# Semaphore thresholds at start-up and in the feed-forward loop: x load signalling, the peeled first weight fetch and split, and two ScalarE waits

A Trainium2 kernel in raw Bass, reviewed for correctness before it was run.

## The reference

~~~python
import math
import jax, jax.numpy as jnp
from jax import lax
import numpy as np
D_MODEL = 1024
BATCH = 1
SEQ = 512
DEPTH = 2
HEAD_DIM = 64
ROPE_THETA = 500000.0
NORM_EPS = 1e-6
Q_BLOCK = 128
A_HEADS = 4
A_Q_DIM = A_HEADS * 2 * HEAD_DIM
A_K_DIM = A_HEADS * 2 * HEAD_DIM
A_V_DIM = A_HEADS * 2 * HEAD_DIM
B_HEADS = 8
B_Q_DIM = B_HEADS * HEAD_DIM
B_KV_DIM = HEAD_DIM
IDX_HEADS = 4
IDX_DIM = 32
IDX_Q_DIM = IDX_HEADS * IDX_DIM
IDX_TOPK_MAX = 256
C_HEADS = 8
C_DIM = C_HEADS * HEAD_DIM
MOBA_BLOCK = 256
MOBA_TOPK = 3
MOBA_Q_CHUNK = 64
N_BRANCH = 3
BRANCH_WIDTH = 512
GATE_DIM = N_BRANCH * D_MODEL
IN_SPLIT = (A_Q_DIM, A_K_DIM, A_V_DIM,
            B_Q_DIM, B_KV_DIM, B_KV_DIM, IDX_Q_DIM, IDX_DIM, IDX_HEADS,
            C_DIM, C_DIM, C_DIM,
            GATE_DIM)
D_IN = (A_Q_DIM + A_K_DIM + A_V_DIM + B_Q_DIM + 2 * B_KV_DIM + IDX_Q_DIM + IDX_DIM
        + IDX_HEADS + 3 * C_DIM + GATE_DIM)
D_FF = -(-8 * D_MODEL // (3 * 256)) * 256
kernel_name = "hybrid_diff_dsa_moba_gated_block"
def rms_norm(x, g):
    xf = x.astype(jnp.float32)
    y = xf * lax.rsqrt(jnp.mean(xf * xf, axis=-1, keepdims=True) + NORM_EPS)
    return (y * g.astype(jnp.float32)).astype(x.dtype)
def partial_rope(x, positions):
    rot = x.shape[-1] // 4
    half = rot // 2
    inv = jnp.power(ROPE_THETA, -jnp.arange(half, dtype=jnp.float32) * 2.0 / rot)
    ang = positions.astype(jnp.float32)[:, :, None] * inv
    cos = jnp.cos(ang)[:, :, None, :].astype(x.dtype)
    sin = jnp.sin(ang)[:, :, None, :].astype(x.dtype)
    x1, x2, rest = x[..., :half], x[..., half:rot], x[..., rot:]
    return jnp.concatenate([x1 * cos - x2 * sin, x2 * cos + x1 * sin, rest], axis=-1)
def diff_attention(q, k, v, lam, subln_g, lam_init):
    B, S, H, _, d = q.shape
    nq = S // Q_BLOCK
    qb = q.reshape(B, nq, Q_BLOCK, H, 2, d).swapaxes(0, 1)
    kpos = jnp.arange(S)
    scale = d ** -0.5
    def one_block(args):
        i, qi = args
        qpos = i * Q_BLOCK + jnp.arange(Q_BLOCK)
        logits = jnp.einsum('bqhcd,bkhcd->bhcqk', qi, k,
                            preferred_element_type=jnp.float32) * scale
        causal = kpos[None, :] <= qpos[:, None]
        logits = jnp.where(causal, logits, -jnp.inf)
        p = jax.nn.softmax(logits, axis=-1)
        attn = p[:, :, 0] - lam * p[:, :, 1]
        return jnp.einsum('bhqk,bkhe->bqhe', attn.astype(v.dtype), v)
    out = lax.map(one_block, (jnp.arange(nq), qb))
    out = out.swapaxes(0, 1).reshape(B, S, H, 2 * d)
    out = rms_norm(out, subln_g) * (1.0 - lam_init)
    return out.reshape(B, S, H * 2 * d)
def dsa_attention(q, k, v, iq, ik, iw, topk):
    B, S, H, d = q.shape
    nq = S // Q_BLOCK
    kpos = jnp.arange(S)
    scale = d ** -0.5
    gather = jax.vmap(lambda t, i: t[i])
    qb = q.reshape(B, nq, Q_BLOCK, H, d).swapaxes(0, 1)
    iqb = iq.reshape(B, nq, Q_BLOCK, IDX_HEADS, IDX_DIM).swapaxes(0, 1)
    iwb = iw.reshape(B, nq, Q_BLOCK, IDX_HEADS).swapaxes(0, 1)
    def one_block(args):
        i, qi, iqi, iwi = args
        qpos = i * Q_BLOCK + jnp.arange(Q_BLOCK)
        rel = jax.nn.relu(jnp.einsum('bqhe,bke->bqhk', iqi, ik,
                                     preferred_element_type=jnp.float32))
        score = jnp.einsum('bqh,bqhk->bqk', iwi.astype(jnp.float32), rel)
        score = jnp.where((kpos[None, :] <= qpos[:, None])[None], score, -jnp.inf)
        _, idx = lax.top_k(score, topk)
        valid = idx <= qpos[None, :, None]
        k_sel = gather(k, idx)
        v_sel = gather(v, idx)
        logits = jnp.einsum('bqhd,bqkd->bhqk', qi, k_sel,
                            preferred_element_type=jnp.float32) * scale
        logits = jnp.where(valid[:, None], logits, -jnp.inf)
        p = jax.nn.softmax(logits, axis=-1)
        return jnp.einsum('bhqk,bqkd->bqhd', p.astype(v.dtype), v_sel)
    out = lax.map(one_block, (jnp.arange(nq), qb, iqb, iwb))
    return out.swapaxes(0, 1).reshape(B, S, H * d)
def moba_attention(q, k, v):
    B, S, H, d = q.shape
    nb = -(-S // MOBA_BLOCK)
    pad = nb * MOBA_BLOCK - S
    def to_blocks(t):
        t = jnp.pad(t, ((0, 0), (0, pad), (0, 0), (0, 0)))
        return t.reshape(B, nb, MOBA_BLOCK, H, d).transpose(0, 3, 1, 2, 4)
    kb, vb = to_blocks(k), to_blocks(v)
    kmean = jnp.mean(kb.astype(jnp.float32), axis=3)
    ntop = min(MOBA_TOPK, nb - 1)
    nc = S // MOBA_Q_CHUNK
    qc_all = q.reshape(B, nc, MOBA_Q_CHUNK, H, d).swapaxes(0, 1)
    scale = d ** -0.5
    blk_ids = jnp.arange(nb)
    gather = jax.vmap(jax.vmap(lambda t, i: t[i]))
    def one_chunk(args):
        c, qc = args
        qpos = c * MOBA_Q_CHUNK + jnp.arange(MOBA_Q_CHUNK)
        own = (c * MOBA_Q_CHUNK) // MOBA_BLOCK
        k_own = lax.dynamic_index_in_dim(kb, own, axis=2, keepdims=False)
        v_own = lax.dynamic_index_in_dim(vb, own, axis=2, keepdims=False)
        kpos_own = own * MOBA_BLOCK + jnp.arange(MOBA_BLOCK)
        lo = jnp.einsum('bqhd,bhkd->bhqk', qc, k_own,
                        preferred_element_type=jnp.float32) * scale
        lo = jnp.where(kpos_own[None, :] <= qpos[:, None], lo, -jnp.inf)
        if ntop == 0:
            p = jax.nn.softmax(lo, axis=-1)
            return jnp.einsum('bhqk,bhkd->bqhd', p.astype(v.dtype), v_own)
        gate = jnp.einsum('bqhd,bhnd->bhqn', qc.astype(jnp.float32), kmean)
        gate = jnp.where(blk_ids < own, gate, -jnp.inf)
        _, idx = lax.top_k(gate, ntop)
        valid = idx < own
        k_sel = gather(kb, idx)
        v_sel = gather(vb, idx)
        lp = jnp.einsum('bqhd,bhqnkd->bhqnk', qc, k_sel,
                        preferred_element_type=jnp.float32) * scale
        lp = jnp.where(valid[..., None], lp, -jnp.inf)
        lp = lp.reshape(B, H, MOBA_Q_CHUNK, ntop * MOBA_BLOCK)
        p = jax.nn.softmax(jnp.concatenate([lo, lp], axis=-1), axis=-1)
        po = p[..., :MOBA_BLOCK].astype(v.dtype)
        pp = p[..., MOBA_BLOCK:].reshape(B, H, MOBA_Q_CHUNK, ntop, MOBA_BLOCK).astype(v.dtype)
        return (jnp.einsum('bhqk,bhkd->bqhd', po, v_own)
                + jnp.einsum('bhqnk,bhqnkd->bqhd', pp, v_sel))
    out = lax.map(one_chunk, (jnp.arange(nc), qc_all))
    return out.swapaxes(0, 1).reshape(B, S, H * d)
def hybrid_mixer(h, positions, w_in, w_branch, w_out, lq1, lk1, lq2, lk2, subln_g, lam_init):
    B, S, _ = h.shape
    proj = jnp.einsum('bsd,de->bse', h, w_in)
    offsets = [int(o) for o in np.cumsum(IN_SPLIT)[:-1]]
    (a_q, a_k, a_v, b_q, b_k, b_v, i_q, i_k, i_w,
     c_q, c_k, c_v, gates) = jnp.split(proj, offsets, axis=-1)
    a_q = partial_rope(a_q.reshape(B, S, 2 * A_HEADS, HEAD_DIM), positions)
    a_k = partial_rope(a_k.reshape(B, S, 2 * A_HEADS, HEAD_DIM), positions)
    a_q = a_q.reshape(B, S, A_HEADS, 2, HEAD_DIM)
    a_k = a_k.reshape(B, S, A_HEADS, 2, HEAD_DIM)
    a_v = a_v.reshape(B, S, A_HEADS, 2 * HEAD_DIM)
    lam = (jnp.exp(jnp.sum(lq1.astype(jnp.float32) * lk1.astype(jnp.float32)))
           - jnp.exp(jnp.sum(lq2.astype(jnp.float32) * lk2.astype(jnp.float32)))
           + lam_init)
    y_a = diff_attention(a_q, a_k, a_v, lam, subln_g, lam_init)
    topk = min(IDX_TOPK_MAX, S // 4)
    b_q = partial_rope(b_q.reshape(B, S, B_HEADS, HEAD_DIM), positions)
    b_k = partial_rope(b_k.reshape(B, S, 1, HEAD_DIM), positions)[:, :, 0]
    i_q = partial_rope(i_q.reshape(B, S, IDX_HEADS, IDX_DIM), positions)
    i_k = partial_rope(i_k.reshape(B, S, 1, IDX_DIM), positions)[:, :, 0]
    y_b = dsa_attention(b_q, b_k, b_v, i_q, i_k, i_w, topk)
    c_q = partial_rope(c_q.reshape(B, S, C_HEADS, HEAD_DIM), positions)
    c_k = partial_rope(c_k.reshape(B, S, C_HEADS, HEAD_DIM), positions)
    c_v = c_v.reshape(B, S, C_HEADS, HEAD_DIM)
    y_c = moba_attention(c_q, c_k, c_v)
    g = jax.nn.sigmoid(gates.reshape(B, S, N_BRANCH, D_MODEL))
    ys = jnp.stack([y_a, y_b, y_c], axis=2)
    branches = jnp.einsum('bsnw,nwd->bsnd', ys, w_branch)
    merged = jnp.sum(g * branches, axis=2)
    return jnp.einsum('bsd,de->bse', merged, w_out)
def swiglu(h, w_ffn_in, w_ffn_out):
    gu = jnp.einsum('bsd,df->bsf', h, w_ffn_in)
    gt, up = jnp.split(gu, 2, axis=-1)
    return jnp.einsum('bsf,fd->bsd', jax.nn.silu(gt) * up, w_ffn_out)
def setup_inputs(seed: int = 0) -> dict:
    key = jax.random.key(seed)
    ks = jax.random.split(key, 14)
    f32 = jnp.float32
    x = jax.random.normal(ks[0], (BATCH, SEQ, D_MODEL), f32)
    offset = jax.random.randint(ks[1], (BATCH, 1), 0, 1024, dtype=jnp.int32)
    positions = (offset + jnp.arange(SEQ, dtype=jnp.int32)[None, :]).astype(jnp.int32)
    w_in = jax.random.normal(ks[2], (DEPTH, D_MODEL, D_IN), f32) * D_MODEL ** -0.5
    w_branch = jax.random.normal(ks[3], (DEPTH, N_BRANCH, BRANCH_WIDTH, D_MODEL), f32) * BRANCH_WIDTH ** -0.5
    w_out = jax.random.normal(ks[4], (DEPTH, D_MODEL, D_MODEL), f32) * D_MODEL ** -0.5
    lambda_q1 = jax.random.normal(ks[5], (DEPTH, HEAD_DIM), f32) * 0.1
    lambda_k1 = jax.random.normal(ks[6], (DEPTH, HEAD_DIM), f32) * 0.1
    lambda_q2 = jax.random.normal(ks[7], (DEPTH, HEAD_DIM), f32) * 0.1
    lambda_k2 = jax.random.normal(ks[8], (DEPTH, HEAD_DIM), f32) * 0.1
    subln_g = 1.0 + 0.02 * jax.random.normal(ks[9], (DEPTH, 2 * HEAD_DIM), f32)
    norm_g = 1.0 + 0.02 * jax.random.normal(ks[10], (DEPTH, 4, D_MODEL), f32)
    w_ffn_in = jax.random.normal(ks[11], (DEPTH, D_MODEL, 2 * D_FF), f32) * D_MODEL ** -0.5
    w_ffn_out = jax.random.normal(ks[12], (DEPTH, D_FF, D_MODEL), f32) * D_FF ** -0.5
    return {"x": x, "positions": positions, "w_in": w_in, "w_branch": w_branch,
            "w_out": w_out, "lambda_q1": lambda_q1, "lambda_k1": lambda_k1,
            "lambda_q2": lambda_q2, "lambda_k2": lambda_k2, "subln_g": subln_g,
            "norm_g": norm_g, "w_ffn_in": w_ffn_in, "w_ffn_out": w_ffn_out}
def reference(x, positions, w_in, w_branch, w_out, lambda_q1, lambda_k1, lambda_q2,
              lambda_k2, subln_g, norm_g, w_ffn_in, w_ffn_out):
    for l in range(DEPTH):
        lam_init = 0.8 - 0.6 * math.exp(-0.3 * l)
        h = rms_norm(x, norm_g[l, 0])
        m = hybrid_mixer(h, positions, w_in[l], w_branch[l], w_out[l], lambda_q1[l],
                         lambda_k1[l], lambda_q2[l], lambda_k2[l], subln_g[l], lam_init)
        x = x + rms_norm(m, norm_g[l, 1])
        h = rms_norm(x, norm_g[l, 2])
        x = x + rms_norm(swiglu(h, w_ffn_in[l], w_ffn_out[l]), norm_g[l, 3])
    return x
_drawn_inputs = setup_inputs
def setup_inputs(seed=0):
    import zlib
    import numpy as np
    out = dict(_drawn_inputs(seed))
    spreads = {}
    factors = {}
    for name, (base, spread) in spreads.items():
        noise = np.random.default_rng([zlib.crc32(name.encode()), seed]).standard_normal(out[name].shape)
        drawn = base * np.exp(spread * noise) if base else spread * noise
        out[name] = __import__('jax').numpy.asarray(drawn.astype(out[name].dtype))
    for name, factor in factors.items():
        out[name] = (out[name] * factor).astype(out[name].dtype)
    return out
~~~

## The kernel before

This version passed the check below.

Parts that the change does not touch are left out, as marked.

~~~python
import math
from contextlib import ExitStack
import numpy as np
import concourse.bass as bass
from concourse import mybir
from concourse.alu_op_type import AluOpType as ALU
P = 128
DEPTH, SEQ, D = 2, 512, 1024
KD = D // P
NT = SEQ // P
HD = 64
NPAIR = 4
WIDTH = 512
KW = WIDTH // P
FF = 2816
KF = FF // P
TOPK = min(256, SEQ // 4)
EPS = 1e-6
SCALE = HD ** -0.5
GCOLS = 2048
ARENA_KIB = 89
BIG = 1e30
TAKEN = -3e38
G_QKV = (0, 12, 23)
G_GATE = (6, 17, 29)
G_OUT = 35
G_FIN = 39
G_FOUT = 61
NG = 72
T_QKV = (0, 28, 52)
T_GATE = (12, 36, 64)
T_FIN = 80
NTILE = 124
RING = 4
TILES_OF = dict([(g, 2) for b in (0, 2) for g in range(G_QKV[b], G_QKV[b] + 6)]
                + list(zip(range(G_QKV[1], G_QKV[1] + 5), (2, 2, 2, 1, 1)))
                + [(G_GATE[b] + 3 * half + i, (2, 2, 4)[i]) for b in range(3) for half in range(2) for i in range(3)]
                + [(g, 2) for g in range(G_FIN, G_FOUT)])
TILE_DONE, NACC = [], 0
for _g in sorted(TILES_OF):
    for _i in range(TILES_OF[_g]):
        if _i == TILES_OF[_g] - 1:
            TILE_DONE.append(("group", _g))
        else:
            NACC += 1
            TILE_DONE.append(("tile", NACC))
ACC_FIN = TILE_DONE[T_FIN][1]
assert len(TILE_DONE) == NTILE
Y_DONE = ([("tile", m // 2 + 1) if m % 2 == 0 else ("group", G_OUT + m // 2) for m in range(KD)],
          [("tile", KD // 2 + m + 1) if m < KD - 1 else ("group", NG - 1) for m in range(KD)])
NY = KD // 2 + KD - 1
ROPE_AT = (0, 8, 15)
NROPE = 23
UNITS = NPAIR * NT
NU = 3 * UNITS
NBC = 2 * UNITS
C_INV64, C_SGN64, C_INV32, C_SGN32, NCONST = 0, 1, 2, 3, 4
def lam_init(layer):
    return 0.8 - 0.6 * math.exp(-0.3 * layer)
def two_pi_parts():
    left, parts = 2 * math.pi, []
    for _ in range(3):
        step = 2.0 ** (math.floor(math.log2(left)) - 7)
        parts.append(math.floor(left / step) * step)
        left -= parts[-1]
    return parts + [left]
def trunk(nc, x_in, pos_in, w_in, lam_in, subg_in, g_in, const_in, out):
    f32, f32r, bf16, i32 = mybir.dt.float32, mybir.dt.float32r, mybir.dt.bfloat16, mybir.dt.int32
    ACT = mybir.ActivationFunctionType
    X = mybir.AxisListType.X
    ctx = ExitStack()
    with ctx:
        def sb(name, shape, dt=f32):
            return ctx.enter_context(nc.sbuf_tensor(name, shape, dt))
        def sem(name):
            return ctx.enter_context(nc.semaphore(name))
        x = sb("x", [P, KD, SEQ])
        hhi = sb("hhi", [P, KD, SEQ], f32r)
        hlo = sb("hlo", [P, KD, SEQ], f32r)
        raw = [sb(f"raw{s}", [P, GCOLS]) for s in range(2)]
        whi = [sb(f"whi{s}", [P, GCOLS], f32r) for s in range(2)]
        wlo = [sb(f"wlo{s}", [P, GCOLS], f32r) for s in range(2)]
        cos64, sin64, cos32, sin32 = (sb(n, [P, SEQ]) for n in ("cos64", "sin64", "cos32", "sin32"))
        tmp = [sb(f"tmp{i}", [P, SEQ]) for i in range(3)]
# ... lines 85 to 90 left out
        eps = sb("eps", [P, 1])
        g_all = sb("g_all", [P, DEPTH, 4 * KD])
        g_cur = sb("g_cur", [P, 4 * KD])
        subg_all = sb("subg_all", [P, DEPTH, P])
        subg = sb("subg", [P, P])
        lam_s = sb("lam_s", [P, DEPTH, 2])
        neglam_all = sb("neglam_all", [P, DEPTH])
        neglam = sb("neglam", [P, 1])
        negmax = sb("negmax", [P, UNITS, 2])
# ... lines 100 to 110 left out
        def at(name, kib, shape, dt=f32):
            return nc.alloc_sbuf_tensor_at(name, shape, dt, offset=arena_at + kib * 1024)
        lam_v = at("lam_v", 0, [P, DEPTH * 4, HD])
        q = at("q", 0, [P, NPAIR, SEQ])
        k = at("k", 8, [P, NPAIR, SEQ])
# ... lines 116 to 118 left out
        bvw = at("bvw", 28, [P, NT, P])
        maskb = at("maskb", 30, [P, NT - 1, SEQ], bf16)
        score = at("score", 33, [P, SEQ])
        term = at("term", 35, [P, SEQ])
        ytok = at("ytok", 37, [P, UNITS, P])
        prob = [at(f"prob{i}", 45 + 4 * i, [P, 2, SEQ]) for i in range(3)]
        pt = [at(f"pt{i}", 57 + 4 * i, [P, 2, NT, P]) for i in range(2)]
        yhi = at("yhi", 45, [P, KW, SEQ], f32r)
        ylo = at("ylo", 53, [P, KW, SEQ], f32r)
        gate = at("gate", 65, [P, RING, SEQ])
        merged = at("merged", 73, [P, KD, SEQ])
        mhi = at("mhi", 0, [P, KD, SEQ], f32r)
        mlo = at("mlo", 16, [P, KD, SEQ], f32r)
        rs = at("rs", 65, [P, SEQ])
        res = [at(f"res{i}", 67 + 2 * i, [P, SEQ]) for i in range(2)]
        ahi = at("ahi", 0, [P, KF, SEQ], f32r)
        alo = at("alo", 44, [P, KF, SEQ], f32r)
        ps = ctx.enter_context(nc.psum_tensor("ps", [P, 8, SEQ], f32))
        x_loaded, small_loaded, stored = sem("x_loaded"), sem("small_loaded"), sem("stored")
        consts_made, lam_dots_ready, prelude_exp = sem("consts_made"), sem("lam_dots_ready"), sem("prelude_exp")
        angle_ready, sin_done = sem("angle_ready"), sem("sin_done")
        raw_full = [sem(f"raw_full{s}") for s in range(2)]
        whi_ready = [sem(f"whi_ready{s}") for s in range(2)]
        w_ready = [sem(f"w_ready{s}") for s in range(2)]
        group_done = [sem(f"group_done{s}") for s in range(2)]
        acc_ready = sem("acc_ready")
        acc_free = [sem(f"acc_free{b}") for b in range(RING)]
        sq_ready, sq_used, std_ready = sem("sq_ready"), sem("sq_used"), sem("std_ready")
        pre_ready, hhi_ready, h_ready, x_ready = sem("pre_ready"), sem("hhi_ready"), sem("h_ready"), sem("x_ready")
        y_ready, y0_copied = sem("y_ready"), sem("y0_copied")
        rope_ready = sem("rope_ready")
        idx_ready, idx_used, mask_ready = sem("idx_ready"), sem("idx_used"), sem("mask_ready")
        s_ready, max_ready, exp_ready, diff_ready = sem("s_ready"), sem("max_ready"), sem("exp_ready"), sem("diff_ready")
        t_ready, pt0_ready, pt1_ready = sem("t_ready"), sem("pt0_ready"), sem("pt1_ready")
        o_ready, ytok_ready, ysq_ready, ystd_ready = sem("o_ready"), sem("ytok_ready"), sem("ysq_ready"), sem("ystd_ready")
        ynorm_ready, yt_ready, yhi_ready, y_split = sem("ynorm_ready"), sem("yt_ready"), sem("yhi_ready"), sem("y_split")
        m_split = sem("m_split")
        act_split = sem("act_split")
        def units():
            for u in range(UNITS):
                yield u, u // NT, u % NT, (u % NT + 1) * P
        block = ctx.enter_context(nc.Block())
        @block.sync
        def _(sp):
            sp.dma_start(const[:], const_in).then_inc(small_loaded, 16)
            sp.dma_start(tmp[0][:].bitcast(i32), pos_in.to_broadcast([P, SEQ])).then_inc(small_loaded, 16)
            sp.dma_start(x[:], x_in).then_inc(x_loaded, 16)
            sp.dma_start(g_all[:], g_in).then_inc(small_loaded, 16)
            sp.dma_start(subg_all[:].rearrange("p l n -> p (l n)"), subg_in.to_broadcast([P, DEPTH * P])).then_inc(small_loaded, 16)
            sp.dma_start(lam_v[:].rearrange("p l n -> p (l n)"), lam_in.to_broadcast([P, DEPTH * 4 * HD])).then_inc(small_loaded, 16)
            with sp.Fori(0, DEPTH * NG // 2) as j:
                for s in range(2):
                    sp.wait_ge(w_ready[s], j)
                    sp.dma_start(raw[s][:], w_in[bass.ds(j * 2 + s, 1), :, :].rearrange("g p n -> (g p) n")).then_inc(raw_full[s], 16)
            for c in range(KD):
                sp.wait_ge(x_ready, DEPTH * 2 * KD - KD + c + 1)
                sp.dma_start(out[:, c, :], x[:, c, :]).then_inc(stored, 16)
            sp.wait_ge(stored, 16 * KD)
        @block.gpsimd
        def _(pool):
            for t in (ident, identb, causal, causalb):
                pool.memset(t[:], 0.0).then_inc(consts_made, 1)
            pool.memset(ones[:], 1.0).then_inc(consts_made, 1)
            pool.memset(eps[:], EPS).then_inc(consts_made, 1)
            pool.wait_ge(consts_made, 6)
            for t in (ident, identb):
                pool.affine_select(out=t[:], in_=t[:], compare_op=ALU.not_equal, fill=1.0, base=0,
                                   pattern=[[-1, P]], channel_multiplier=1).then_inc(consts_made, 1)
            for t in (causal, causalb):
                pool.affine_select(out=t[:], in_=t[:], compare_op=ALU.is_ge, fill=-BIG, base=0,
                                   pattern=[[-1, P]], channel_multiplier=1).then_inc(consts_made, 1)
            passed = pool.alloc_register("passed")
            now = pool.alloc_register("now")
            pool.reg_mov(passed, 0)
            with pool.Fori(16, 16 * (DEPTH * NG // 2) + 16, 16) as loaded:
                pool.reg_add(now, passed, 1)
                for s in range(2):
                    pool.wait_ge(raw_full[s], 16)
                    pool.wait_ge(raw_full[s], loaded)
                    pool.wait_ge(group_done[s], passed)
                    pool.tensor_copy(whi[s][:], raw[s][:]).then_inc(whi_ready[s], 1)
                    pool.wait_ge(whi_ready[s], now)
                    pool.tensor_tensor(wlo[s][:], raw[s][:], whi[s][:].bitcast(f32), ALU.subtract).then_inc(w_ready[s], 1)
                pool.reg_add(passed, passed, 1)
        @block.tensor
        def _(pe):
            pe.wait_ge(consts_made, 10)
            def group_wait(l, g):
                pe.wait_ge(w_ready[g % 2], l * (NG // 2) + g // 2 + 1)
            def bank_wait(l, t):
                if t >= RING:
                    pe.wait_ge(acc_free[t % RING], l * (NTILE // RING) + t // RING)
            def product(dst, terms, rhs):
                rhi, rlo = rhs
                n = len(terms)
                for i, (wh, wl, c) in enumerate(terms):
                    pe.matmul(dst, wh, rhi(c), start=(i == 0), stop=False)
                    pe.matmul(dst, wh, rlo(c), start=False, stop=False)
                    last = pe.matmul(dst, wl, rhi(c), start=False, stop=(i == n - 1))
                return last
            def cols(s, kk, width, c0, n):
                o = kk * width + c0
                return whi[s][:, o:o + n], wlo[s][:, o:o + n]
            h = (lambda c: hhi[:, c, :], lambda c: hlo[:, c, :])
            y = (lambda c: yhi[:, c, :], lambda c: ylo[:, c, :])
            m_ = (lambda c: mhi[:, c, :], lambda c: mlo[:, c, :])
            def feature_tiles(l, g, t, n=2, nk=KD, width=256, rhs=h):
                group_wait(l, g)
                for i in range(n):
                    bank_wait(l, t + i)
                    last = product(ps[:, (t + i) % RING, :],
                                   [(*cols(g % 2, kk, width, i * P, P), kk) for kk in range(nk)], rhs)
                    last.then_inc(group_done[g % 2] if i == n - 1 else acc_ready, 1)
            def token_tiles(l, g, t, ntile, per, width):
                group_wait(l, g)
                s = g % 2
                for i in range(ntile):
                    bank_wait(l, t + i)
                    for j in range(per):
                        tt = i * per + j
                        dst = ps[:, (t + i) % RING, j * width:(j + 1) * width]
                        for kk in range(KD):
                            hh, hl = (a[:, kk, tt * P:(tt + 1) * P] for a in (hhi, hlo))
                            wh, wl = (a[s][:, kk * 256:kk * 256 + width] for a in (whi, wlo))
                            pe.matmul(dst, hh, wh, start=(kk == 0), stop=False)
                            pe.matmul(dst, hh, wl, start=False, stop=False)
                            last = pe.matmul(dst, hl, wh, start=False, stop=(kk == KD - 1))
                    last.then_inc(group_done[s] if i == ntile - 1 else acc_ready, 1)
            def statistic(l, n):
                for c in range(KD):
# ... lines 249 to 262 left out
            def logits(l, b, u, p, i, w):
# ... lines 264 to 268 left out
                for c in range(2):
                    r = slice(HD * c, HD * c + HD)
                    kt = k[r, 0 if b == 1 else p, 0:w]
                    bank = 2 * (u % 2) + c
                    pe.matmul(ps[:, bank, 0:w], q[r, p, i * P:(i + 1) * P], kt, start=True, stop=False)
                    if b == 1 and i >= 1:
                        mm = pe.matmul(ps[:, bank, 0:w], identb[:], maskb[:, i - 1, 0:w], start=False, stop=True)
                    else:
                        mm = pe.matmul(ps[:, bank, i * P:w], identb[:], causalb[:], start=False, stop=True)
                mm.then_inc(s_ready, 1)
            def pt_bank(b, u, c):
                return 4 + (u % 2 if b == 0 else c)
            def transposes(l, b, u, p, i, w):
                n = l * NU + b * UNITS + u
                if b == 0:
                    pe.wait_ge(diff_ready, l * UNITS + u + 1)
                    if u >= 2:
                        pe.wait_ge(pt0_ready, n - 1)
                else:
                    pe.wait_ge(exp_ready, n + 1)
                    if u >= 1:
# ... lines 290 to 309 left out
            def attention(l, b):
                pe.wait_ge(rope_ready, l * NROPE + (ROPE_AT + (NROPE,))[b + 1])
                for bank in range(RING):
                    pe.wait_ge(acc_free[bank], l * (NTILE // RING) + T_GATE[b] // RING)
                every = list(units())
                for n in range(UNITS + 3):
# ... lines 316 to 332 left out
            def gates_and_branch(l, b):
                for half in range(2):
# ... lines 335 to 339 left out
                    feature_tiles(l, g + 2, t + 4, n=4, nk=KW, width=512, rhs=y)
            with pe.Fori(0, DEPTH) as l:
                statistic(l, 0)
                pe.wait_ge(h_ready, l * 2 * KD + KD)
                for b in range(3):
# ... lines 345 to 348 left out
                    if b == 1:
                        feature_tiles(l, g + 3, t + 6, n=1)
                        token_tiles(l, g + 4, t + 7, 1, NT, P)
                        indexer(l)
                    else:
                        feature_tiles(l, g + 3, t + 6)
                        token_tiles(l, g + 4, t + 8, 2, 2, 256)
# ... lines 356 to 358 left out
                    gates_and_branch(l, b)
                for bank in range(RING):
                    pe.wait_ge(acc_free[bank], l * (NTILE // RING) + T_FIN // RING)
                pe.wait_ge(m_split, l * KD + KD)
                for g in range(4):
                    group_wait(l, G_OUT + g)
                    s = (G_OUT + g) % 2
                    for i in range(2):
                        last = product(ps[:, 2 * g + i, :], [(*cols(s, kk, 256, i * P, P), kk) for kk in range(KD)], m_)
                        last.then_inc(group_done[s] if i else y_ready, 1)
                statistic(l, 1)
                statistic(l, 2)
                with pe.Fori(0, KF // 2) as j:
                    pe.wait_ge(h_ready, l * 2 * KD + 2 * KD)
                    for i in range(2):
                        g = G_FIN + i
                        s = g % 2
                        pe.wait_ge(w_ready[s], l * (NG // 2) + j + (g // 2 + 1))
                        for a in range(2):
                            bank = (2 * i + a) % RING
                            pe.wait_ge(acc_free[bank], l * (NTILE // RING) + j + T_FIN // RING)
                            last = product(ps[:, bank, :], [(*cols(s, kk, 256, a * P, P), kk) for kk in range(KD)], h)
                            last.then_inc(group_done[s] if a else acc_ready, 1)
                for bank in range(RING):
                    pe.wait_ge(acc_free[bank], l * (NTILE // RING) + NTILE // RING)
                def ffn_out(s, rhs, first, final):
                    for m in range(KD):
# ... lines 386 to 391 left out
                        if m == KD - 1:
                            last.then_inc(group_done[s], 1)
                        elif final:
                            last.then_inc(y_ready, 1)
                def act_static(k0):
                    return lambda kk: (ahi[:, k0 + kk, :], alo[:, k0 + kk, :])
                group_wait(l, G_FOUT)
                pe.wait_ge(act_split, l * KF + KF)
                ffn_out(G_FOUT % 2, act_static(0), True, False)
                with pe.Fori(0, 4) as j:
                    for i in range(2):
                        g = G_FOUT + 1 + i
                        pe.wait_ge(w_ready[g % 2], l * (NG // 2) + j + (g // 2 + 1))
                        ffn_out(g % 2, lambda kk: tuple(a[:, bass.ds(j * 4 + (2 + 2 * i + kk), 1), :].rearrange("p a n -> p (a n)")
                                                        for a in (ahi, alo)), False, False)
                for i in range(2):
                    g = G_FOUT + 9 + i
                    group_wait(l, g)
                    ffn_out(g % 2, act_static(KF - 4 + 2 * i), False, i == 1)
                statistic(l, 3)
        @block.scalar
        def _(act):
            act.wait_ge(consts_made, 10)
            act.wait_ge(lam_dots_ready, 1)
            act.activation(lam_s[:], lam_s[:], ACT.Exp).then_inc(prelude_exp, 1)
            for i, (dst, sgn) in enumerate(((cos64, None), (sin64, C_SGN64), (cos32, None), (sin32, C_SGN32))):
                act.wait_ge(angle_ready, i + 1)
                scale = 1.0 if sgn is None else const[:, sgn:sgn + 1]
                act.activation(dst[:], dst[:], ACT.Sin, scale=scale).then_inc(sin_done, 1)
            act.wait_ge(x_loaded, 16)
            def square(l, n, c, src):
                at_ = l * 4 * KD + n * KD + c
                if c >= 3:
                    act.wait_ge(sq_used, at_ - 2)
                act.activation(tmp[c % 3][:], src, ACT.Square).then_inc(sq_ready, 1)
            def deviation(l, n):
                act.wait_ge(sq_used, l * 4 * KD + (n + 1) * KD)
                act.activation(tmp[0][:], ps[:, 0, :], ACT.Sqrt, scale=1.0 / D, bias=eps[:]).then_inc(std_ready, 1)
            def pre_norm(l, n):
                for c in range(KD):
                    act.wait_ge(x_ready, l * 2 * KD + (c + 1 if n else 0))
                    square(l, n, c, x[:, c, :])
                deviation(l, n)
                for c in range(KD):
                    act.wait_ge(pre_ready, l * 2 * KD + (n // 2) * KD + c + 1)
                    act.activation(hhi[:, c, :], tmp[1 + c % 2][:], ACT.Copy).then_inc(hhi_ready, 1)
            def result_norm(l, n):
                for m in range(KD):
                    how, count = Y_DONE[n // 2][m]
                    if how == "group":
                        act.wait_ge(group_done[count % 2], l * (NG // 2) + count // 2 + 1)
                    else:
                        act.wait_ge(y_ready, l * NY + count)
                    square(l, n, m, ps[:, m, :])
                deviation(l, n)
            def tile_wait(l, t):
                how, count = TILE_DONE[t]
                if how == "group":
                    act.wait_ge(group_done[count % 2], l * (NG // 2) + count // 2 + 1)
                else:
                    act.wait_ge(acc_ready, l * NACC + count)
            def exponentials(l, b, u, p, i, w):
# ... lines 454 to 461 left out
            def copy_transposed(l, b, u, p, i, w):
                n = l * NU + b * UNITS + u
                act.wait_ge(t_ready, n + 1)
                if u >= 2:
                    act.wait_ge(o_ready, n - 1)
                bank = 4 + (u % 2 if b == 0 else 0)
                act.activation(pt[u % 2][:, 0, 0:i + 1, :], ps[:, bank, 0:w].rearrange("p (k q) -> p k q", q=P),
                               ACT.Copy).then_inc(pt0_ready, 1)
            with act.Fori(0, DEPTH) as l:
                pre_norm(l, 0)
                for b in range(3):
                    t = T_QKV[b]
                    if b == 1:
                        tile_wait(l, t + 7)
                        act.activation(bvw[:].rearrange("p t n -> p (t n)"), ps[:, (t + 7) % RING, :], ACT.Copy)\
                           .then_inc(acc_free[(t + 7) % RING], 1)
                    else:
                        for n in range(4):
                            tile_wait(l, t + 8 + n)
                            vg, hf = n // 2, n % 2
                            act.activation(v[:, 2 * hf:2 * hf + 2, vg * 256:(vg + 1) * 256],
                                           ps[:, (t + n) % RING, :].rearrange("p (t n) -> p t n", t=2), ACT.Copy)\
                               .then_inc(acc_free[(t + n) % RING], 1)
                    every = list(units())
                    for n in range(UNITS + 3):
                        if n < UNITS:
                            exponentials(l, b, *every[n])
                        if 0 <= n - 2 < UNITS:
                            copy_transposed(l, b, *every[n - 2])
                        if b == 0 and n >= 3:
                            u = n - 3
                            act.wait_ge(ysq_ready, l * UNITS + u)
                            act.wait_ge(ytok_ready, l * NU + u + 1)
                            act.activation(unused[:], ytok[:, u, :], ACT.Square, accum_out=ysq[:, u:u + 1]).then_inc(ysq_ready, 1)
                    if b == 0:
                        act.wait_ge(ysq_ready, l * UNITS + UNITS)
                        act.activation(ystd[:], ysq[:], ACT.Sqrt, scale=1.0 / (2 * HD), bias=eps[:]).then_inc(ystd_ready, 1)
                    for p in range(NPAIR):
                        act.wait_ge(yt_ready, l * 3 * NPAIR + b * NPAIR + p + 1)
                        act.activation(yhi[:, p, :], ps[:, 4 + p % 2, :], ACT.Copy).then_inc(yhi_ready, 1)
                    for half in range(2):
                        for i in range(4):
                            t = T_GATE[b] + 8 * half + i
                            tile_wait(l, t)
                            act.activation(gate[:, i, :], ps[:, t % RING, :], ACT.Sigmoid)\
                               .then_inc(acc_free[t % RING], 1)
                result_norm(l, 1)
                pre_norm(l, 2)
                with act.Fori(0, KF // 2) as j:
                    for i in range(2):
                        act.wait_ge(acc_ready, l * NACC + j * 2 + (ACC_FIN + i))
                        act.wait_ge(act_split, l * KF + j * 2)
                        act.activation(tmp[i][:], ps[:, 2 * i, :], ACT.Silu)\
                           .then_inc(acc_free[2 * i], 1)
                result_norm(l, 3)
        @block.vector
        def _(dve):
            parts = two_pi_parts()
            dve.wait_ge(small_loaded, 16 * 5)
            lam4 = lam_v[:].rearrange("p (l v) d -> p l v d", v=4)
            lam_q, lam_k = lam4[:, :, 0:2, :], lam4[:, :, 2:4, :]
            lam_p = tmp[1][:, 0:DEPTH * 2 * HD].rearrange("p (l v d) -> p l v d", l=DEPTH, v=2)
            dve.tensor_tensor(lam_p, lam_q, lam_k, ALU.mult)
            dve.drain()
            dve.tensor_reduce(lam_s[:], lam_p, axis=X, op=ALU.add).then_inc(lam_dots_ready, 1)
            dve.wait_ge(prelude_exp, 1)
            for layer in range(DEPTH):
                dve.tensor_tensor(neglam_all[:, layer:layer + 1], lam_s[:, layer, 1:2], lam_s[:, layer, 0:1], ALU.subtract)
                dve.drain()
                dve.tensor_scalar(neglam_all[:, layer:layer + 1], neglam_all[:, layer:layer + 1], lam_init(layer), None, ALU.subtract)
                dve.tensor_scalar(subg_all[:, layer, :], subg_all[:, layer, :], 1.0 - lam_init(layer), None, ALU.mult)
            dve.tensor_copy(tmp[1][:], tmp[0][:].bitcast(i32))
            dve.drain()
            for dst, inv, turn in ((cos64, C_INV64, 0.25), (sin64, C_INV64, 0.0), (cos32, C_INV32, 0.25), (sin32, C_INV32, 0.0)):
                dve.drain()
                dve.tensor_scalar(tmp[2][:], tmp[1][:], const[:, inv:inv + 1], None, ALU.mult)
                dve.drain()
                magic = 1.5 * 2 ** 23
                dve.tensor_scalar(dst[:], tmp[2][:], 1 / (2 * math.pi), turn, ALU.mult, ALU.add)
                dve.drain()
                dve.tensor_scalar(dst[:], dst[:], magic, None, ALU.add)
                dve.drain()
                dve.tensor_scalar(dst[:], dst[:], magic, None, ALU.subtract)
                dve.drain()
                for part in parts:
# ... lines 547 to 549 left out
                dve.drain()
                dve.tensor_scalar(dst[:], tmp[2][:], -3.1415925, None, ALU.max).then_inc(angle_ready, 1)
            dve.wait_ge(sin_done, 4)
            swap = {n: [*range(n // 8, n // 4), *range(n // 8), *range(n // 4, 32)] for n in (64, 32)}
            def tile_wait(l, t):
                dve.drain()
                how, count = TILE_DONE[t]
                if how == "group":
                    dve.wait_ge(group_done[count % 2], l * (NG // 2) + count // 2 + 1)
                else:
                    dve.wait_ge(acc_ready, l * NACC + count)
            def rotate(l, t, dst, cos, sin, mask, scale=1.0):
                src = ps[:, t % RING, :]
                tile_wait(l, t)
                dve.scalar_tensor_tensor(tmp[2][:], src, scale, cos[:], ALU.mult, ALU.mult)
                dve.stream_shuffle(tmp[1][:], src, mask).then_inc(acc_free[t % RING], 1)
                dve.drain()
                dve.scalar_tensor_tensor(tmp[1][:], tmp[1][:], scale, sin[:], ALU.mult, ALU.mult)
# ... lines 568 to 574 left out
            def pre_norm(l, n):
                inverse_deviation(l, n)
                at_ = l * 2 * KD + (n // 2) * KD
                for c in range(KD + 1):
                    if c < KD:
                        if c >= 2:
                            dve.wait_ge(hhi_ready, at_ + c - 1)
                            dve.wait_ge(h_ready, at_ + c - 1)
                        dve.scalar_tensor_tensor(tmp[1 + c % 2][:], x[:, c, :], g_cur[:, n * KD + c:n * KD + c + 1], rs[:],
                                                 ALU.mult, ALU.mult).then_inc(pre_ready, 1)
                    if c >= 1:
                        dve.wait_ge(hhi_ready, at_ + c)
                        dve.wait_ge(pre_ready, at_ + c)
                        dve.tensor_tensor(hlo[:, c - 1, :], tmp[1 + (c - 1) % 2][:], hhi[:, c - 1, :].bitcast(f32),
                                          ALU.subtract).then_inc(h_ready, 1)
            def result_norm(l, n):
                dve.drain()
                dve.wait_ge(sq_ready, l * 4 * KD + n * KD + 1)
                dve.tensor_copy(y0[:], ps[:, 0, :]).then_inc(y0_copied, 1)
                inverse_deviation(l, n)
                for c in range(KD):
                    if c >= 2:
                        dve.wait_ge(x_ready, l * 2 * KD + (n // 2) * KD + c - 1)
                    src = y0[:] if c == 0 else ps[:, c, :]
                    dve.scalar_tensor_tensor(res[c % 2][:], src, g_cur[:, n * KD + c:n * KD + c + 1], rs[:],
                                             ALU.mult, ALU.mult)
                    dve.drain()
                    dve.tensor_tensor(x[:, c, :], x[:, c, :], res[c % 2][:], ALU.add).then_inc(x_ready, 1)
            def top_k(l):
                for i in range(1, NT):
                    w = (i + 1) * P
                    iw = bvw[:, i, HD:HD + 4]
                    dve.drain()
                    dve.wait_ge(idx_ready, l * (NT - 1) + i)
                    if i == 1:
                        t = T_GATE[1] - 1
                        dve.wait_ge(acc_free[t % RING], l * (NTILE // RING) + t // RING + 1)
                    for hh in range(4):
                        dst = score if hh == 0 else term
                        op = dve.tensor_scalar(dst[:, 0:w], ps[:, 4 + hh, 0:w], 0.0, iw[:, hh:hh + 1], ALU.max, ALU.mult)
                        if hh == 3:
# ... lines 616 to 633 left out
            def after_exp(l, b, u, p, i, w):
# ... lines 635 to 637 left out
                if b == 0:
                    pr = prob[u % 3]
                    dve.drain()
                    dve.tensor_tensor(rinv[:, u, 1:2], rinv[:, u, 1:2], neglam[:], ALU.mult)
                    dve.tensor_scalar(pr[:, 0, 0:w], pr[:, 0, 0:w], rinv[:, u, 0:1], None, ALU.mult)
                    dve.drain()
                    dve.scalar_tensor_tensor(pr[:, 0, 0:w], pr[:, 1, 0:w], rinv[:, u, 1:2], pr[:, 0, 0:w],
# ... lines 645 to 651 left out
            def results(l, b, u, p, i, w):
                dve.wait_ge(o_ready, l * NU + b * UNITS + u + 1)
                o = ps[:, 6 + u % 2, :]
                if b == 0:
                    op = dve.tensor_copy(ytok[:, u, :], o[:, 0:P])
                else:
                    for c in range(2):
                        op = dve.tensor_scalar(ytok[:, u, c * HD:(c + 1) * HD], o[:, c * HD:(c + 1) * HD],
                                               rinv[:, u, c:c + 1], None, ALU.mult)
                op.then_inc(ytok_ready, 1)
            with dve.Fori(0, DEPTH) as l:
                dve.drain()
                dve.tensor_copy(g_cur[:], g_all[:, bass.ds(l, 1), :].rearrange("p a n -> p (a n)"))
# ... lines 665 to 668 left out
                for b in range(3):
# ... lines 670 to 672 left out
                    if b == 1:
# ... lines 674 to 676 left out
                        top_k(l)
                    else:
                        for i in range(4):
                            rotate(l, t + 4 + i, k[:, i, :], cos64, sin64, swap[64])
# ... lines 681 to 698 left out
                    for p in range(NPAIR):
                        dve.wait_ge(yhi_ready, l * 3 * NPAIR + b * NPAIR + p + 1)
                        dve.tensor_tensor(ylo[:, p, :], ps[:, 4 + p % 2, :], yhi[:, p, :].bitcast(f32), ALU.subtract).then_inc(y_split, 1)
                    for m in range(KD):
                        t = T_GATE[b] + 8 * (m // 4) + 4 + m % 4
                        tile_wait(l, t)
                        dve.wait_ge(acc_free[t % RING], l * (NTILE // RING) + t // RING)
                        dst = merged[:, m, :] if b == 0 else tmp[1][:]
                        dve.tensor_tensor(dst, ps[:, t % RING, :], gate[:, m % 4, :], ALU.mult)\
                           .then_inc(acc_free[t % RING], 1)
                        if b:
                            dve.drain()
                            dve.tensor_tensor(merged[:, m, :], merged[:, m, :], tmp[1][:], ALU.add)
                        if b == 2:
                            dve.drain()
                            dve.tensor_copy(mhi[:, m, :], merged[:, m, :])
                            dve.drain()
                            dve.tensor_tensor(mlo[:, m, :], merged[:, m, :], mhi[:, m, :].bitcast(f32), ALU.subtract).then_inc(m_split, 1)
                result_norm(l, 1)
                pre_norm(l, 2)
                with dve.Fori(0, KF // 2) as j:
                    for i in range(2):
                        dve.drain()
                        dve.wait_ge(group_done[(G_FIN + i) % 2], l * (NG // 2) + j + ((G_FIN + i) // 2 + 1))
                        dve.wait_ge(acc_free[2 * i], l * (NTILE // RING) + j + (T_FIN // RING + 1))
                        f = bass.ds(j * 2 + i, 1)
                        ah, al = (a[:, f, :].rearrange("p a n -> p (a n)") for a in (ahi, alo))
                        dve.tensor_tensor(tmp[2][:], tmp[i][:], ps[:, 2 * i + 1, :], ALU.mult).then_inc(acc_free[2 * i + 1], 1)
                        dve.drain()
                        dve.tensor_copy(ah, tmp[2][:])
                        dve.drain()
                        dve.tensor_tensor(al, tmp[2][:], ah.bitcast(f32), ALU.subtract).then_inc(act_split, 1)
                result_norm(l, 3)
def groups(a, width):
# ... lines 733 to 735 left out
    return a.transpose(3, 0, 2, 1, 4).reshape(-1, P, GCOLS)
def weight_stream(w_in, w_branch, w_out, w_ffn_in, w_ffn_out):
    stream = []
    for layer in range(DEPTH):
# ... lines 740 to 765 left out
def kernel(x, positions, w_in, w_branch, w_out, lambda_q1, lambda_k1, lambda_q2, lambda_k2, subln_g, norm_g,
# ... lines 767 to 781 left out
    args = [nc.dram_tensor(n, a.shape, mybir.dt.from_np(a.dtype), kind="ExternalInput").ap() for n, a in arrays.items()]
    out = nc.dram_tensor("out", (P, KD, SEQ), mybir.dt.float32, kind="ExternalOutput").ap()
# ... lines 784 to 788 left out
~~~

## The change

The change removes waits whose threshold is zero on the first trip and drops one semaphore. The load of x now counts into `x_ready` with an offset `X0 = 16`, and the first weight fetch and split for both slots are peeled out of their loops. ScalarE skips the empty first `ysq_ready` wait. In the feed-forward loop it waits for the VectorE multiply that frees `tmp[i]` instead of for the whole activation split, so it can start the next Silu earlier.

~~~diff
--- before.py
+++ after.py
@@ -48,8 +48,9 @@
 assert len(TILE_DONE) == NTILE
 Y_DONE = ([("tile", m // 2 + 1) if m % 2 == 0 else ("group", G_OUT + m // 2) for m in range(KD)],
           [("tile", KD // 2 + m + 1) if m < KD - 1 else ("group", NG - 1) for m in range(KD)])
 NY = KD // 2 + KD - 1
+X0 = 16
 ROPE_AT = (0, 8, 15)
 NROPE = 23
 UNITS = NPAIR * NT
 NU = 3 * UNITS
@@ -133,9 +134,9 @@
         res = [at(f"res{i}", 67 + 2 * i, [P, SEQ]) for i in range(2)]
         ahi = at("ahi", 0, [P, KF, SEQ], f32r)
         alo = at("alo", 44, [P, KF, SEQ], f32r)
         ps = ctx.enter_context(nc.psum_tensor("ps", [P, 8, SEQ], f32))
-        x_loaded, small_loaded, stored = sem("x_loaded"), sem("small_loaded"), sem("stored")
+        small_loaded, stored = sem("small_loaded"), sem("stored")
         consts_made, lam_dots_ready, prelude_exp = sem("consts_made"), sem("lam_dots_ready"), sem("prelude_exp")
         angle_ready, sin_done = sem("angle_ready"), sem("sin_done")
         raw_full = [sem(f"raw_full{s}") for s in range(2)]
         whi_ready = [sem(f"whi_ready{s}") for s in range(2)]
@@ -161,18 +162,20 @@
         @block.sync
         def _(sp):
             sp.dma_start(const[:], const_in).then_inc(small_loaded, 16)
             sp.dma_start(tmp[0][:].bitcast(i32), pos_in.to_broadcast([P, SEQ])).then_inc(small_loaded, 16)
-            sp.dma_start(x[:], x_in).then_inc(x_loaded, 16)
+            sp.dma_start(x[:], x_in).then_inc(x_ready, X0)
             sp.dma_start(g_all[:], g_in).then_inc(small_loaded, 16)
             sp.dma_start(subg_all[:].rearrange("p l n -> p (l n)"), subg_in.to_broadcast([P, DEPTH * P])).then_inc(small_loaded, 16)
             sp.dma_start(lam_v[:].rearrange("p l n -> p (l n)"), lam_in.to_broadcast([P, DEPTH * 4 * HD])).then_inc(small_loaded, 16)
-            with sp.Fori(0, DEPTH * NG // 2) as j:
+            for s in range(2):
+                sp.dma_start(raw[s][:], w_in[s]).then_inc(raw_full[s], 16)
+            with sp.Fori(1, DEPTH * NG // 2) as j:
                 for s in range(2):
                     sp.wait_ge(w_ready[s], j)
                     sp.dma_start(raw[s][:], w_in[bass.ds(j * 2 + s, 1), :, :].rearrange("g p n -> (g p) n")).then_inc(raw_full[s], 16)
             for c in range(KD):
-                sp.wait_ge(x_ready, DEPTH * 2 * KD - KD + c + 1)
+                sp.wait_ge(x_ready, X0 + DEPTH * 2 * KD - KD + c + 1)
                 sp.dma_start(out[:, c, :], x[:, c, :]).then_inc(stored, 16)
             sp.wait_ge(stored, 16 * KD)
         @block.gpsimd
         def _(pool):
@@ -186,20 +189,25 @@
                                    pattern=[[-1, P]], channel_multiplier=1).then_inc(consts_made, 1)
             for t in (causal, causalb):
                 pool.affine_select(out=t[:], in_=t[:], compare_op=ALU.is_ge, fill=-BIG, base=0,
                                    pattern=[[-1, P]], channel_multiplier=1).then_inc(consts_made, 1)
-            passed = pool.alloc_register("passed")
-            now = pool.alloc_register("now")
-            pool.reg_mov(passed, 0)
-            with pool.Fori(16, 16 * (DEPTH * NG // 2) + 16, 16) as loaded:
+            def split(s, loaded, passed, now):
+                if passed is not None:
+                    pool.wait_ge(raw_full[s], 16)
+                pool.wait_ge(raw_full[s], loaded)
+                if passed is not None:
+                    pool.wait_ge(group_done[s], passed)
+                pool.tensor_copy(whi[s][:], raw[s][:]).then_inc(whi_ready[s], 1)
+                pool.wait_ge(whi_ready[s], now)
+                pool.tensor_tensor(wlo[s][:], raw[s][:], whi[s][:].bitcast(f32), ALU.subtract).then_inc(w_ready[s], 1)
+            for s in range(2):
+                split(s, 16, None, 1)
+            passed, now = pool.alloc_register("passed"), pool.alloc_register("now")
+            pool.reg_mov(passed, 1)
+            with pool.Fori(32, 16 * (DEPTH * NG // 2) + 16, 16) as loaded:
                 pool.reg_add(now, passed, 1)
                 for s in range(2):
-                    pool.wait_ge(raw_full[s], 16)
-                    pool.wait_ge(raw_full[s], loaded)
-                    pool.wait_ge(group_done[s], passed)
-                    pool.tensor_copy(whi[s][:], raw[s][:]).then_inc(whi_ready[s], 1)
-                    pool.wait_ge(whi_ready[s], now)
-                    pool.tensor_tensor(wlo[s][:], raw[s][:], whi[s][:].bitcast(f32), ALU.subtract).then_inc(w_ready[s], 1)
+                    split(s, loaded, passed, now)
                 pool.reg_add(passed, passed, 1)
         @block.tensor
         def _(pe):
             pe.wait_ge(consts_made, 10)
@@ -417,9 +425,8 @@
             for i, (dst, sgn) in enumerate(((cos64, None), (sin64, C_SGN64), (cos32, None), (sin32, C_SGN32))):
                 act.wait_ge(angle_ready, i + 1)
                 scale = 1.0 if sgn is None else const[:, sgn:sgn + 1]
                 act.activation(dst[:], dst[:], ACT.Sin, scale=scale).then_inc(sin_done, 1)
-            act.wait_ge(x_loaded, 16)
             def square(l, n, c, src):
                 at_ = l * 4 * KD + n * KD + c
                 if c >= 3:
                     act.wait_ge(sq_used, at_ - 2)
@@ -428,9 +435,9 @@
                 act.wait_ge(sq_used, l * 4 * KD + (n + 1) * KD)
                 act.activation(tmp[0][:], ps[:, 0, :], ACT.Sqrt, scale=1.0 / D, bias=eps[:]).then_inc(std_ready, 1)
             def pre_norm(l, n):
                 for c in range(KD):
-                    act.wait_ge(x_ready, l * 2 * KD + (c + 1 if n else 0))
+                    act.wait_ge(x_ready, l * 2 * KD + (X0 + (c + 1 if n else 0)))
                     square(l, n, c, x[:, c, :])
                 deviation(l, n)
                 for c in range(KD):
                     act.wait_ge(pre_ready, l * 2 * KD + (n // 2) * KD + c + 1)
@@ -489,9 +496,10 @@
                         if 0 <= n - 2 < UNITS:
                             copy_transposed(l, b, *every[n - 2])
                         if b == 0 and n >= 3:
                             u = n - 3
-                            act.wait_ge(ysq_ready, l * UNITS + u)
+                            if u:
+                                act.wait_ge(ysq_ready, l * UNITS + u)
                             act.wait_ge(ytok_ready, l * NU + u + 1)
                             act.activation(unused[:], ytok[:, u, :], ACT.Square, accum_out=ysq[:, u:u + 1]).then_inc(ysq_ready, 1)
                     if b == 0:
                         act.wait_ge(ysq_ready, l * UNITS + UNITS)
@@ -509,9 +517,9 @@
                 pre_norm(l, 2)
                 with act.Fori(0, KF // 2) as j:
                     for i in range(2):
                         act.wait_ge(acc_ready, l * NACC + j * 2 + (ACC_FIN + i))
-                        act.wait_ge(act_split, l * KF + j * 2)
+                        act.wait_ge(acc_free[2 * i + 1], l * (NTILE // RING) + j + T_FIN // RING)
                         act.activation(tmp[i][:], ps[:, 2 * i, :], ACT.Silu)\
                            .then_inc(acc_free[2 * i], 1)
                 result_norm(l, 3)
         @block.vector
@@ -593,9 +601,9 @@
                 dve.tensor_copy(y0[:], ps[:, 0, :]).then_inc(y0_copied, 1)
                 inverse_deviation(l, n)
                 for c in range(KD):
                     if c >= 2:
-                        dve.wait_ge(x_ready, l * 2 * KD + (n // 2) * KD + c - 1)
+                        dve.wait_ge(x_ready, l * 2 * KD + (X0 + (n // 2) * KD + c - 1))
                     src = y0[:] if c == 0 else ps[:, c, :]
                     dve.scalar_tensor_tensor(res[c % 2][:], src, g_cur[:, n * KD + c:n * KD + c + 1], rs[:],
                                              ALU.mult, ALU.mult)
                     dve.drain()
~~~

## The check

The check is the build for the chip, then a run in the instruction-level simulator with its race detector on. The run must end, and the outputs must be finite and agree with the reference within bounds. The ways it can end:

A. it passes
B. a data race: two accesses to the same memory (SBUF, PSUM or DRAM) that nothing orders, a PSUM bank conflict among them
C. a semaphore race: a wait that different increments can meet, or an increment or clear that is not ordered with a wait and can change what the wait sees
D. deadlock or hang: instructions wait on each other for ever, whether the build finds the cycle, the simulator stops, or the run times out
E. NaN or inf turns up in an output or on the way
F. wrong values: finite, but they differ from the reference by more than the check allows
G. a read of memory that was never written or still holds another tile's data, or an access out of bounds
H. the build refuses the kernel: no space, an operand or instruction that the hardware rules do not allow, or a check of the builder such as low-precision accumulation
I. the chip stops the program with an error

## The review, before the run

**x_ready carrying a DMA and VectorE increments.** This is the place that deserves the least trust, because one semaphore now takes +16 from a DMA and +1 from VectorE. The Trainium skill's page "DMA: Bandwidth & Descriptors" advises dedicating a semaphore to a DMA, starting it at 0 and waiting for the full 16.
- It starts at 0, and the first wait on it is ScalarE's `l * 2 * KD + (X0 + 0)` = 16.
- VectorE cannot increment before that wait is met. Its first `x_ready` increment is in `result_norm(0, 1)`, which depends on ScalarE's squares of x. So 16 can only mean the completed load, and the two sources are causally ordered.
- Layer 0, n=2 waits 17..24. Layer 1, n=0 waits 32 = 16 + 16. Layer 1, n=2 waits 33..40.
- VectorE's own wait at c=2 is `l*16 + 16 + (n//2)*8 + 1`, the first increment of that norm.
- The stores wait 41..48, and the total is 16 + 2·2·8 = 48. Every visible `x_ready` wait is shifted. PE and VectorE receive the load's ordering through `sq_ready` and `std_ready`, as before.

**Weight fetch.** Two static loads plus `Fori(1, 72)` give 72 loads per slot. Trip j waits `w_ready[s] >= j`, so the subtract that last reads `raw[s]` is done before the overwrite. `w_in[s]` is a `[P, GCOLS]` slice, matching `raw[s][:]`.

**Weight split.** One static split plus `Fori(32, 1168, 16)`, which is 71 trips, makes 72.
- On trip k (1..71), `loaded` = 16(k+1), `passed` = k and `now` = k+1, the old values for the same group.
- The static split needs no `group_done` wait, since nothing has read `whi` or `wlo` yet. It still waits `raw_full[s] >= 16` and `whi_ready[s] >= 1`.
- The cycle sync → Pool → PE → Pool starts without a prior increment, so there is no deadlock.

**Silu loop, `tmp[i]` reuse.** ScalarE overwrites `tmp[i]`. Its reader is `dve.tensor_tensor(tmp[2][:], tmp[i][:], ps[:, 2 * i + 1, :], ALU.mult).then_inc(acc_free[2 * i + 1], 1)`.
- Tiles 0..79 give each bank 20 increments before this loop, and each layer gives 124/4 = 31.
- The threshold `l*31 + j + 20` is therefore exactly the multiply of trip j−1 with the same i.
- The next increment of that bank needs this Silu's `acc_free[2i]`, so it cannot come early and meet the wait falsely.
- On j=0 the threshold is already met. The earlier readers of `tmp[0]` and `tmp[1]` are ordered through `h_ready` → PE → `acc_ready`.
- The write after ScalarE's own previous Silu is ordered through VectorE's wait on `acc_free[2i]`.

**What the dropped `act_split` wait still covered.** `tmp[2]`, `ahi` and `alo` belong to VectorE inside this loop. After it, ScalarE's squares overwrite `tmp[0..2]` only after `y_ready`. PE produces that after `act_split >= l*KF + KF`, so all 22 splits are finished.

**PSUM in the Silu loop.** ScalarE reads bank 2i and VectorE reads bank 2i+1. PE rewrites each only after its own `acc_free` count, and these waits are untouched. No new bank overlap appears.

**ysq and `unused`.** Skipping the wait at u=0 loses nothing. In layer 0 the threshold was 0. In layer 1 it was 16, which ScalarE already awaited before the layer 0 `ystd` Sqrt. The Sqrt's read of `ysq` is ordered before layer 1 through `ystd_ready` and the later VectorE and PE chain.

**Deadlock.** Silu j waits for multiply j−1, which waits for Silu j−1 and PE group j−1. The chain only points backwards.

**Numerics, shapes, uninitialised reads.** No arithmetic, layout or dtype changes. Every buffer is still written before it is read.

**Remaining doubt.** A builder or detector rule against mixing DMA and engine increments on one semaphore would bite. So would a use of `x_loaded` or an unshifted `x_ready` wait in the lines not shown. Neither is indicated by the visible code.

Chances: A 87%, B 3%, C 4%, D 1%, E 0.5%, F 1%, G 0.5%, H 2.5%, I 0.5%.
Forecast: A.

## The result

The version passed the check.

## Which parts matter

Each of these was run through the same check:

- the change without its part at lines 137 to 165 (from `x_loaded, small_loaded, stored = sem("x_loaded"), sem("small_loaded"),`) of the kernel before: deadlocked ("DeadlockException: Deadlock detected! / simulate(): machine quiescent with 15 timeline(s) still parked — deadlock: /   core 0 I-166: parked on SemWait { wait: SyncWait { sync_type: semaphore, id: 114, ant_name: Some("group_done0"), wait_mode: sem_ge_reg, wait_value: None, wait_reg: Some("Pool_passed") }, receive_overhead_ns: 35 }")
- the change without its part at lines 169 to 174 (from `with sp.Fori(0, DEPTH * NG // 2) as j:`) of the kernel before: failed with a data race ("RaceCondition: Single-core race (core 0) / WRITE(x) without proper synchronization with prior op READ(x) that updates stored to 16, but this WRITE only waited on stored >= 0. The prior op is SDMA packets on HWDGE queue of SP (qSPDynamicHW) engines 0,1,2,3,4,5,6,7,8,9,10,11,12,13,14,15 (#150 on engine 0). / Prior Instruction I-109 :  SP DMACopy wait:S[x_ready]>=25 out=[dt.float32@out_set:[[4096, 128], [1, 512]]] in=[dt.float32@x_set:[[4096, 128], [1, 512]]] queue=qSPDynamicHW mode=Copy oob_is_err=True cce_op=AluOpType.bypass single_packet=False ant_dge_pr")

## Why

The deciding place is `x_ready`, which now counts both the load of x and VectorE's adds. The load is issued with `.then_inc(x_ready, X0)`, and each add in `result_norm` increments by one. The total is 16 + 2·2·8 = 48.

- ScalarE waits 16 in layer 0 before the first square, 17..24 for `pre_norm(0, 2)`, 32 for layer 1 and 33..40 for `pre_norm(1, 2)`.
- The stores wait 41..48.
- The first wait of 16 cannot be met by adds, because the first add needs ScalarE's squares (`dve.wait_ge(sq_ready, l * 4 * KD + n * KD + 1)`), and those follow that wait. So every increment before 16 comes from the load.

**Run without lines 137 to 165.** The load counted into `x_loaded` again, while ScalarE still waited for `X0`. In code order, ScalarE stands at the first `act.wait_ge(x_ready, ...)` in `pre_norm(0, 0)`, needing 16. The only remaining increments of `x_ready` stand later, in VectorE's `result_norm`, behind those same squares. ScalarE therefore waits for VectorE, and VectorE cannot get there without ScalarE.

The printed waiter, Pool on `group_done0` against `Pool_passed`, follows from this by the code. The loop starts from `pool.reg_mov(passed, 1)`, and PE's first `group_done[0]` increment comes after `statistic(l, 0)` and the `h_ready` wait. The message does not print ScalarE's own wait.

**Run without lines 169 to 174.** The stores waited `DEPTH * 2 * KD - KD + c + 1`, which is 25 for c = 0. The report prints exactly `wait:S[x_ready]>=25`.

Sync leaves its weight loop only after `w_ready[1] >= 71`. Pool's 71st split of that slot needed `group_done[1] >= 70`, so PE had finished group 139, which is group 67 of layer 1. That lies past `G_FOUT` = 61, hence after the first residual add of layer 1, and `x_ready` was at least 40. All the store waits 25..32 were already met.

The store of chunk 0 could then read x while the last add was still to come. By this count, the unordered WRITE is the chunk 0 add of `result_norm(1, 3)`. The report does not print that instruction. With the shift the store waits 41, which is that add's own increment.

The same run also put the old fetch loop back, yet its report names only `x`. But Sync had left that loop before the stores, so the old fetch loop ran to its end without a report, and in this run peeling the fetch was not needed.

**Peeled fetch and split.** Two static loads plus 71 trips give 72 loads per slot. `pool.Fori(32, 16 * (DEPTH * NG // 2) + 16, 16)` runs 71 trips, with `loaded` = 16(k+1), `passed` = k and `now` = k+1. Starting `passed` at 0 would let a split overwrite `whi` while PE reads it (not run).

**Silu loop.** The last reader of `tmp[i]` is the multiply, which increments `acc_free[2 * i + 1]`. Each bank has 20 increments before the loop and 31 per layer, so `l * (NTILE // RING) + j + T_FIN // RING` is, from the second trip on, the multiply of the trip before. One more would make Silu wait for the multiply that waits for it. Without `j`, the overwrite would lose its order (neither run).

**ysq.** The skipped wait had threshold 0 in layer 0. In layer 1 it had 16, which ScalarE had already waited for before the layer 0 `Sqrt`.

No run left out the Pool, `ysq` or Silu parts. Their safety rests on the pass and on this counting.

## On a chip

No run on a chip is shown. The Trainium skill's "DMA: Bandwidth & Descriptors" advises a dedicated semaphore for a DMA and says that only the full 16 means all data landed. By the code, no other increment of `x_ready` can come before that 16, so the mix should hold, but hardware timing is untested.

## The review in hindsight

The forecast was right. The deciding step was writing out every `x_ready` threshold and adding why the sources cannot mix: "VectorE cannot increment before that wait is met." Both runs with a part left out bear on exactly this semaphore, which the review had named as deserving the least trust.

Its closing doubt also named the right slip, "an unshifted `x_ready` wait". The second run put such a wait back at the stores, and a data race followed.

The Silu threshold was also settled by numbers, 20 and 31, together with the note that the next increment of that bank needs this Silu. That closed both a false meeting and a deadlock.

At least one sentence leans on code not printed: "PE and VectorE receive the load's ordering through `sq_ready` and `std_ready`, as before." `statistic` and `inverse_deviation` are mostly left out, so that order was taken over from the version that passed. This is a fair inference, not a flaw in the verdict.

## What to carry to other kernels

When a semaphore gains an offset, list every increment and every wait on it across all engines and change them together. In the runs above, the load's increment left on the old semaphore gave a deadlock, and a final wait left unshifted was met too early and gave a race. If a DMA and an engine share a semaphore and a wait for 16 is to mean the completed load, show that no engine increment can come before the DMA's full 16, since the skill page says lower counts do not mean the data has landed. In a deadlock report, follow the printed waiter back to the wait whose increment cannot come.
